# A change to a kernel

A Trainium2 kernel in Tile for eight cores. Each change is traced through the code before it is run; then its result is given, and at the end why.

## The inputs

From the reference program:

~~~python
D_MODEL = 1024
BATCH = 1
SEQ = 1024
DEPTH = 1
MIX_WIDTH = D_MODEL
DIFF_WIDTH = MIX_WIDTH // 2
RET_WIDTH = MIX_WIDTH - DIFF_WIDTH
N_DIFF_HEADS = 4
DIFF_V_DIM = DIFF_WIDTH // N_DIFF_HEADS
DIFF_QK_DIM = DIFF_V_DIM // 2
N_RET_HEADS = 4
RET_V_DIM = RET_WIDTH // N_RET_HEADS
RET_QK_DIM = RET_V_DIM // 2
DIFF_QK_COLS = N_DIFF_HEADS * 2 * DIFF_QK_DIM
RET_QK_COLS = N_RET_HEADS * RET_QK_DIM
SPLIT_SIZES = (DIFF_QK_COLS, DIFF_QK_COLS, DIFF_WIDTH, RET_QK_COLS, RET_QK_COLS, RET_WIDTH, RET_WIDTH)
SPLIT_POINTS = (512, 1024, 1536, 1792, 2048, 2560)
IN_COLS = 3072
ROPE_THETA = 500000.0
ROPE_FRACTION = 4
RET_THETA = 10000.0
Q_BLOCK = 128
RET_CHUNK = 128
N_KEYS = 128
N_EXPERTS = N_KEYS * N_KEYS
PEER_HEADS = 8
PEER_TOPK = 16
PEER_KEY_DIM = 256
PEER_TOKEN_BLOCK = 128
EPS = 1e-6
kernel_name = 'hybrid_diffattn_retnet_peer_encoder'
_drawn_inputs = setup_float32
def setup_float32(seed: int = 0) -> dict:
    key = jax.random.key(0)
    ks = jax.random.split(key, 16)
    f32 = jnp.float32
    nrm = jax.random.normal
    x = nrm(ks[0], (BATCH, SEQ, D_MODEL), f32)
    attn_norm_g = 1.0 + 0.02 * nrm(ks[1], (DEPTH, D_MODEL), f32)
    w_in = nrm(ks[2], (DEPTH, D_MODEL, IN_COLS), f32) * D_MODEL ** -0.5
    diff_lambda = 0.1 * nrm(ks[3], (DEPTH, 4, DIFF_QK_DIM), f32)
    diff_norm_g = 1.0 + 0.02 * nrm(ks[4], (DEPTH, DIFF_V_DIM), f32)
    gammas = 1.0 - jnp.exp2(-5.0 - jnp.arange(N_RET_HEADS, dtype=f32))
    base = jnp.log(-jnp.log(gammas))
    ret_log_decay = base[None, None, :] + 0.05 * nrm(ks[5], (DEPTH, 2, N_RET_HEADS), f32)
    ret_norm_g = 1.0 + 0.02 * nrm(ks[6], (DEPTH, N_RET_HEADS, RET_V_DIM), f32)
    w_out = nrm(ks[7], (DEPTH, MIX_WIDTH, D_MODEL), f32) * MIX_WIDTH ** -0.5
    ffn_norm_g = 1.0 + 0.02 * nrm(ks[8], (DEPTH, D_MODEL), f32)
    peer_w_query = nrm(ks[9], (DEPTH, D_MODEL, PEER_HEADS * PEER_KEY_DIM), f32) * D_MODEL ** -0.5
    peer_sub_keys = nrm(ks[10], (DEPTH, PEER_HEADS, 2, N_KEYS, PEER_KEY_DIM // 2), f32) * (PEER_KEY_DIM // 2) ** -0.5
    peer_u = nrm(ks[11], (DEPTH, N_EXPERTS, D_MODEL), f32) * D_MODEL ** -0.5
    peer_v = nrm(ks[12], (DEPTH, N_EXPERTS, D_MODEL), f32) * PEER_HEADS ** -0.5
    final_norm_g = 1.0 + 0.02 * nrm(ks[13], (D_MODEL,), f32)
    return {'x': x, 'attn_norm_g': attn_norm_g, 'w_in': w_in, 'diff_lambda': diff_lambda,
            'diff_norm_g': diff_norm_g, 'ret_log_decay': ret_log_decay, 'ret_norm_g': ret_norm_g,
            'w_out': w_out, 'ffn_norm_g': ffn_norm_g, 'peer_w_query': peer_w_query,
            'peer_sub_keys': peer_sub_keys, 'peer_u': peer_u, 'peer_v': peer_v,
            'final_norm_g': final_norm_g}
def setup_float32(seed=0):
    import zlib
    import numpy as np
    out = dict(_drawn_inputs(seed))
    spreads = {}
    factors = {'diff_lambda': 5.582,
     'diff_norm_g': 10.19,
     'ret_norm_g': 11.058,
     'ffn_norm_g': 7.558,
     'final_norm_g': 20.765}
    for name, (base, spread) in spreads.items():
        noise = np.random.default_rng([zlib.crc32(name.encode()), seed]).standard_normal(out[name].shape)
        drawn = base * np.exp(spread * noise) if base else spread * noise
        out[name] = __import__('jax').numpy.asarray(drawn.astype(out[name].dtype))
    for name, factor in factors.items():
        out[name] = (out[name] * factor).astype(out[name].dtype)
    return out
def setup_inputs():
    return {k: jnp.asarray(v).astype(jnp.bfloat16) for k, v in setup_float32(0).items()}
~~~

## The kernel

This version passes the check below. Parts that the changes do not touch are left out, as marked.

~~~python
import math
import ml_dtypes
import numpy as np
import concourse.bass as bass
from concourse import mybir
BF = mybir.dt.bfloat16
F32 = mybir.dt.float32
I32 = mybir.dt.int32
ALU = mybir.AluOpType
ACT = mybir.ActivationFunctionType
AX = mybir.AxisListType
RG = [list(range(8))]
PSUM = bass.MemoryType.PSUM
DRAM = bass.MemoryType.DRAM
EPS = 1e-6
PAIRS = [(a, b) for a in range(16) for b in range(16 // (a + 1))]
NPAIR = len(PAIRS)
NCH = 8
def input_shard_spec():
    e = (None, ("core_a", "core_b", "hbm"), None)
    return {"x": e, "peer_u": e, "peer_v": e}
def _tables():
    pos = np.arange(1024, dtype=np.float64)
    cos = np.ones((128, 1024))
    sin = np.zeros((128, 1024))
    perm = np.zeros((128, 128), np.float32)
    for base, half, inv in (
        (0, 8, 500000.0 ** (-np.arange(8) * 2.0 / 16)),
        (64, 32, 1.0 / (10000.0 ** np.linspace(0.0, 1.0, 32))),
    ):
        for i in range(half):
            ang = pos * np.float32(inv[i])
            for d in (base + i, base + half + i):
                cos[d] = np.cos(ang)
                sin[d] = np.sin(ang)
            perm[base + half + i, base + i] = -1.0
            perm[base + i, base + half + i] = 1.0
    core = np.zeros((8, 8), np.float32)
    for c in range(8):
        core[c, c // 2] = 1.0
        core[c, 4] = -512.0 * (c % 2)
    bf = ml_dtypes.bfloat16
    cs = np.concatenate([np.eye(128), perm, cos, sin], axis=1).astype(bf)
    row = np.concatenate([np.repeat(np.arange(128), 2), np.repeat(np.arange(16), 16)])[None].astype(bf)
    irow = np.array([list(range(128)) + [a * 16 + b for a, b in PAIRS]], np.int32)
    p = np.arange(128)
    bones = (p[:, None] // 8 == p[None] // 8).astype(np.float32)
    gsel = (np.arange(8)[:, None] == p[None] % 8).astype(bf)
    return cs, row, irow, core, bones, gsel
def kernel(tc, ins, outs):
    nc = tc.nc
    out = outs[0]
    V, S, P, T, Y = nc.vector, nc.scalar, nc.gpsimd, nc.tensor, nc.sync
    cs_np, row_np, irow_np, core_np, bones_np, gsel_np = _tables()
    cs_d = nc.inline_tensor(cs_np, name="cs_tab")
    row_d = nc.inline_tensor(row_np, name="row_tab")
    irow_d = nc.inline_tensor(irow_np, name="irow_tab")
    core_d = nc.inline_tensor(core_np, name="core_tab")
    bones_d = nc.inline_tensor(bones_np, name="bones_tab")
    gsel_d = nc.inline_tensor(gsel_np, name="gsel_tab")
    pid = nc.partition_id()
    head = pid // 2
    half = pid % 2
    w_in, x = ins["w_in"][0], ins["x"][0]
    MAN = {mybir.EngineType.PE, mybir.EngineType.DVE, mybir.EngineType.Activation}
    def after(inst, prev):
        tc.add_manual_dep(
            inst.ins, prev.ins.name, mybir.DependencyInfo(mybir.DependencyClass.Sync, mybir.DependencyReason.DATA), reason="gate"
        )
    def send(name, dst, src, kind, pat, **kw):
        with tc.collective(replica_groups=RG, shared_outs=[dst], sems=1, stream=name) as cc:
            n = cc.remote_dma_broadcast_einops(dst, src, remote_sem=cc.sems[0], **{kind: pat}, **kw)
            cc.wait_inc(cc.sems[0], n, acquire=[dst])
# ... lines 74 to 81 stand in the diff
        core = keep.tile([128, 8], F32, name="core")
        lnb = keep.tile([128, 1], F32, name="lnb")
        irow = keep.tile([128, 128 + NPAIR], I32, name="irow")
        row = keep.tile([128, 512], BF, name="row")
        bones = keep.tile([128, 128], F32, name="bones")
        gfs = keep.tile([128, 128], BF, name="gfs")
        utpool = tc.tile_pool(name="utpool", bufs=1, side="right")
        UT = utpool.__enter__().tile([128, 8, 2048], BF, name="UT")
        wq = [keep.tile([128, 8, 256], BF, name=f"wq{h}") for h in range(8)]
        skT = keep.tile([128, 16, 128], BF, name="skT")
        xown = keep.tile([128, 1024], BF, name="xown")
        xm = keep.tile([128, 1024], F32, name="xm")
        xnT = keep.tile([128, 8, 128], BF, name="xnT")
        st = keep.tile([128, 16], F32, name="st")
        V.memset(lnb[:], math.log(0.125))
        S.activation(st[:, 0:1], lnb[:], ACT.Exp)
        nh = keep.tile([128, 1], F32, name="nh")
        V.memset(nh[:], -0.5)
        def powr(y, v):
            P.tensor_tensor(y, v, nh[:], ALU.pow)
        with (
            tc.tile_pool(name="ph1", bufs=1) as p1,
            tc.tile_pool(name="ph1b", bufs=2) as p1b,
            tc.tile_pool(name="ustage", bufs=6) as ust,
        ):
            Y.dma_start(out=xown[:], in_=x[:, :])
            wqk = p1.tile([128, 8, 2, 128], BF, name="wqk")
            wv = p1.tile([128, 8, 320], BF, name="wv")
            def wload(dst, col, n):
                return Y.dma_start(out=dst, in_=w_in[:, bass.ds(col, n)].rearrange("(t p) c -> p t c", p=128))
            gat = p1.tile([128, 16], BF, name="gat")
            Y.dma_start(out=cs[:], in_=cs_d[:, 0:256])
            Y.dma_start(out=gat[:, 0:8], in_=ins["attn_norm_g"][0].rearrange("(t p) -> p t", p=128))
            wload(wqk[:, :, 1, 0:64], pid * 64 + 512, 64)
            wload(wqk[:, :, 1, 64:128], head * 64 + 1792, 64)
            wload(wqk[:, :, 0, 0:64], pid * 64, 64)
            wload(wqk[:, :, 0, 64:128], head * 64 + 1536, 64)
            cst = p1.tile([128, 2048], BF, name="cst")
            cosT, sinT = cst[:, 0:1024], cst[:, 1024:2048]
            Y.dma_start(out=cst[:], in_=cs_d[:, 256:2304])
            Y.dma_start(out=core[:], in_=core_d[bass.ds(pid, 1), :].partition_broadcast(128))
            ld = p1.tile([128, 8], BF, name="ld")
            lamp = p1.tile([128, 256], BF, name="lamp")
            Y.dma_start(out=ld[:], in_=ins["ret_log_decay"].rearrange("a d h -> a (d h)").partition_broadcast(128))
            Y.dma_start(out=lamp[:], in_=ins["diff_lambda"].rearrange("a d h -> a (d h)").partition_broadcast(128))
            with tc.manual_schedule(engines=MAN):
                gatf = p1.tile([128, 8], F32, name="gatf")
                V.tensor_copy(gatf[:], gat[:, 0:8])
                jk0 = p1b.tile([128, 512], BF, name="raw")
                jk1 = p1b.tile([128, 512], BF, name="u1")
                S.activation(jk0[:], xown[:, 0:512], ACT.Square, accum_out=st[:, 0:1])
                V.tensor_tensor_reduce(jk1[:], xown[:, 512:1024], xown[:, 512:1024], 1.0, 1024 * EPS, ALU.mult, ALU.add, st[:, 1:2])
                V.tensor_scalar(st[:, 2:3], st[:, 0:1], st[:, 1:2], 1.0 / 1024, ALU.add, ALU.mult)
                powr(st[:, 3:4], st[:, 2:3])
                h = p1.tile([128, 1024], BF, name="h")
                V.tensor_scalar(h[:], xown[:], st[:, 3:4], None, ALU.mult)
                ps = psm.tile([128, 8, 128], BF, name="sm")
                for k in range(8):
                    T.transpose(ps[:, k, :], h[:, k * 128 : (k + 1) * 128], ident)
                xT = p1.tile([128, 8, 128], BF, name="xT")
                V.tensor_tensor(xT[:, 0:5], ps[:, 0:5], gatf[:, 0:5, None].to_broadcast([128, 5, 128]), ALU.mult)
                for k in range(5, 8):
                    S.activation(xT[:, k], ps[:, k], ACT.Copy, scale=gatf[:, k : k + 1])
                hT = keep.tile([128, 8, 8, 128], BF, name="hT", tag="xe")
                send("h", hT[:].rearrange("p r k t -> p r (k t)"), xT[:].rearrange("p k t -> p (k t)"), "repeat", "R p f -> S p R f")
                W = 1408
                ldf = p1.tile([128, 8], F32, name="ldf")
                S.activation(ldf[:], ld[:], ACT.Exp)
                tmp8 = p1.tile([128, 2, 4], F32, name="tmp8")
                V.tensor_tensor(tmp8[:], ldf[:].rearrange("p (d h) -> p d h", d=2), core[:, None, 0:4].to_broadcast([128, 2, 4]), ALU.mult)
                lgs = p1.tile([128, 2], F32, name="lgs")
                V.reduce_sum(lgs[:], tmp8[:], axis=AX.X)
                V.tensor_scalar(lgs[:, 0:1], lgs[:, 0:1], -1.0, None, ALU.mult)
                delta_t = p1b.tile([128, 2048], F32, name="pt")
                e1_t = p1b.tile([128, 2048], F32, name="pt")
                delta, e1 = delta_t[:, 0:W], e1_t[:, 0:W]
                P.iota(delta, [[1, W]], base=-384, channel_multiplier=-1, allow_small_or_imprecise_dtypes=True)
                V.tensor_scalar(e1, delta, core[:, 4:5], lgs[:, 0:1], ALU.add, ALU.mult)
                V.tensor_scalar(delta, delta, core[:, 4:5], lgs[:, 1:2], ALU.add, ALU.mult)
                V.tensor_tensor(e1, e1, delta, ALU.min)
                D = p1.tile([128, W], BF, name="D")
                S.activation(D[:], e1, ACT.Exp, bias=lnb[:])
                lprod = p1.tile([128, 2, 64], F32, name="lprod")
                lv = lamp[:].rearrange("p (i j d) -> p i j d", i=2, j=2)
                V.tensor_tensor(lprod[:], lv[:, :, 0], lv[:, :, 1], ALU.mult)
                lam2 = p1.tile([128, 2], F32, name="lam2")
                V.reduce_sum(lam2[:], lprod[:], axis=AX.X)
                S.activation(lam2[:], lam2[:], ACT.Exp)
                nlam = p1.tile([128, 1], F32, name="nlam")
                V.tensor_tensor(nlam[:], lam2[:, 1:2], lam2[:, 0:1], ALU.subtract)
                lam_init = 0.8 - 0.6 * math.exp(0.0)
                V.tensor_scalar(nlam[:], nlam[:], -lam_init, None, ALU.add)
            qd = p1.tile([65, 1024], BF, name="qd")
# ... lines 175 to 201 stand in the diff
                after(Y.dma_start(out=out, in_=in_), gate)
            for dst, col, n in ((wv[:, :, 0:64], pid * 64 + 2560, 64), (wv[:, :, 64:192], head * 128 + 2048, 128), (wv[:, :, 192:320], head * 128 + 1024, 128)):
                after(wload(dst, col, n), gate)
            for j in range(6):
                ut = ust.tile([128, 1024], BF, name="ut")
                gdma(ut[:], u_in[j * 128 : (j + 1) * 128, :])
                utiles.append(ut)
            wo = p1.tile([128, 8, 1024], BF, name="wo")
            for i in range(2):
                gdma(wo[:, i * 4 : i * 4 + 4], ins["w_out"][0][i * 512 : i * 512 + 512].rearrange("(t p) c -> p t c", p=128))
            gdma(gat[:, 8:9], ins["diff_norm_g"].rearrange("a v -> v a"))
            gdma(gat[:, 12:16], ins["ret_norm_g"][0].rearrange("h v -> v h"))
            gffb = p1.tile([128, 1024], BF, name="gffb")
            gdma(gffb[:], ins["ffn_norm_g"][0][None, :].partition_broadcast(128))
            gdma(irow[:], irow_d[:, :].partition_broadcast(128))
            gdma(row[:], row_d[:, :].partition_broadcast(128))
            gdma(bones[:], bones_d[:, :])
            gsl = p1.tile([8, 256], BF, name="gsl")
            gdma(gsl[:, 0:128], gsel_d[:, :])
            gdma(gsl[:, 128:256], ins["final_norm_g"].rearrange("(g n) -> g n", g=8))
            for hh in range(8):
                gdma(wq[hh][:], ins["peer_w_query"][0][:, hh * 256 : hh * 256 + 256].rearrange("(t p) c -> p t c", p=128))
            sk = p1.tile([128, 16, 128], BF, name="sk", tag="wqk")
            gdma(sk[:], ins["peer_sub_keys"][0].rearrange("h p n d -> n (h p) d"))
            for j in range(6, 16):
                ut = ust.tile([128, 1024], BF, name="ut")
                gdma(ut[:], u_in[j * 128 : (j + 1) * 128, :])
# ... lines 229 to 315 stand in the diff
            rv4 = rcv[:].rearrange("p (h m) f -> p h m f", m=2)
            mixt = p1.tile([128, 2048], BF, name="mixt", tag="cst")
            mix = mixt[:, 0:1024].rearrange("p (k t) -> p k t", k=8)
            mixT = mixt[:, 1024:2048].rearrange("p (k t) -> p k t", k=8)
            av = p1.tile([128, 4, 128], F32, name="av")
            ro = p1.tile([128, 4, 128], F32, name="ro")
            rstat = p1.tile([128, 4, 2], F32, name="rstat")
            vv = p1.tile([128, 8], F32, name="vv")
            rr = p1.tile([128, 8], F32, name="rr")
            ssa = p1.tile([128, 4], F32, name="ssa")
            xn = p1.tile([128, 1024], BF, name="xn", tag="h")
            nh4 = nh[:].to_broadcast([128, 4])
# ... lines 328 to 341 stand in the diff
                    V.bn_aggr(rstat[:, hh], bs[:])
                P.tensor_scalar(vv[:, 0:4], ssa[:], 1.0 / 128, EPS, ALU.mult, ALU.add)
                P.tensor_tensor(rr[:, 0:4], vv[:, 0:4], nh4, ALU.pow)
                V.tensor_scalar(vv[:, 4:8], rstat[:, :, 1], EPS, None, ALU.add)
                P.tensor_tensor(rr[:, 4:8], vv[:, 4:8], nh4, ALU.pow)
                for hh in range(4):
                    S.activation(mix[:, hh], av[:, hh], ACT.Copy, scale=rr[:, hh : hh + 1])
                ps = psm.tile([128, 4, 128], BF, name="sm")
                for k in range(4):
                    T.transpose(ps[:, k], mix[:, k], ident)
                for k in range(4):
                    S.activation(mixT[:, k], ps[:, k], ACT.Copy, scale=gmf[:, k : k + 1])
                for hh in range(4):
                    V.tensor_scalar(mix[:, 4 + hh], ro[:, hh], rstat[:, hh, 0:1], rr[:, 4 + hh : 5 + hh], ALU.subtract, ALU.mult)
                V.tensor_tensor(
                    mix[:, 4:8].rearrange("p h (m f) -> p h m f", m=2), mix[:, 4:8].rearrange("p h (m f) -> p h m f", m=2), rv4[:, :, :, 256:320], ALU.mult
                )
                psx = pbig.tile([128, 1024], F32, name="big")
                def wout(n, k):
                    T.matmul(psx[:, n * 512 : n * 512 + 512], lhsT=mixT[:, k], rhs=wo[:, k, n * 512 : n * 512 + 512], start=k == 0, stop=k == 7)
                ps = psm.tile([128, 4, 128], BF, name="sm")
# ... lines 363 to 368 stand in the diff
                for n in range(2):
                    for k in range(4, 8):
                        wout(n, k)
                    V.tensor_tensor(xm[:, n * 512 : n * 512 + 512], psx[:, n * 512 : n * 512 + 512], xown[:, n * 512 : n * 512 + 512], ALU.add)
                    if n == 0:
                        jk = p1b.tile([128, 512], BF, name="raw")
                        S.activation(jk[:], xm[:, 0:512], ACT.Square, accum_out=st[:, 4:5])
                jk = p1b.tile([128, 512], BF, name="u1")
# ... lines 377 to 383 stand in the diff
                for n in range(2):
                    ps = psm.tile([128, 4, 128], BF, name="sm")
                    for k in range(4):
                        T.transpose(ps[:, k], xn[:, (n * 4 + k) * 128 : (n * 4 + k + 1) * 128], ident)
                    (S.copy if n == 0 else V.tensor_copy)(xnT[:, n * 4 : n * 4 + 4], ps[:])
            xe = keep.tile([128, 8, 8, 128], BF, name="xe", tag="xe")
            send("x", xe[:].rearrange("p r k t -> p r (k t)"), xnT[:].rearrange("p k t -> p (k t)"), "repeat", "R p f -> S p R f")
            for g in range(2):
                ps = psm.tile([128, 8, 128], BF, name="sm")
                for k in range(8):
                    T.transpose(ps[:, k], sk[:, g * 8 + k], ident)
                S.copy(skT[:, g * 8 : g * 8 + 8], ps[:])
# ... lines 396 to 403 stand in the diff
        ):
            sE = p2.tile([128, 16, 128], F32, name="sE")
            for g in range(4):
                ps = psm.tile([128, 4, 128], F32, name="sm")
                for i in range(4):
                    hp = g * 4 + i
                    for k in range(8):
                        T.matmul(ps[:, i], lhsT=wq[hp // 2][:, k, hp % 2 * 128 : hp % 2 * 128 + 128], rhs=xnT[:, k], start=k == 0, stop=k == 7)
                qs = p2b.tile([128, 4, 128], BF, name="qs")
                S.copy(qs[:], ps[:])
                ps = psm.tile([128, 4, 128], F32, name="sm")
                for i in range(4):
                    T.matmul(ps[:, i], lhsT=qs[:, i], rhs=skT[:, g * 4 + i], start=True, stop=True)
                V.scalar_tensor_tensor(
                    sE[:, g * 4 : g * 4 + 4].bitcast(I32), ps[:].bitcast(I32), -128, lane[:, None, :].to_broadcast([128, 4, 128]), ALU.bitwise_and, ALU.bitwise_or
                )
            v16 = p2.tile([128, 8, 2, 16], F32, name="v16")
            for t in range(8):
                for p in range(2):
                    sx = p2b.tile([128, 128], F32, name="sx")
                    V.max(v16[:, t, p, 0:8], sE[:, t * 2 + p])
                    V.match_replace(sx[:], v16[:, t, p, 0:8], sE[:, t * 2 + p], -3e38)
                    V.max(v16[:, t, p, 8:16], sx[:])
            idx = p2.tile([128, 8, 2, 16], I32, name="idx")
            V.tensor_scalar(idx[:], v16[:].bitcast(I32), 127, None, ALU.bitwise_and)
            idxf = p2.tile([128, 8, 2, 16], BF, name="idxf")
            V.tensor_copy(idxf[:], idx[:])
            cand = p2.tile([128, 8, NPAIR], F32, name="cand")
            off = 0
            for a in range(5):
                nb = 16 // (a + 1)
                V.tensor_tensor(cand[:, :, off : off + nb], v16[:, :, 1, 0:nb], v16[:, :, 0, a : a + 1].to_broadcast([128, 8, nb]), ALU.add)
                off += nb
            V.tensor_tensor(
                cand[:, :, off : off + 6].rearrange("p h (a b) -> p h a b", b=2),
                v16[:, :, 1, None, 0:2].to_broadcast([128, 8, 3, 2]), v16[:, :, 0, 5:8, None].to_broadcast([128, 8, 3, 2]), ALU.add,
            )
            off += 6
            V.tensor_tensor(cand[:, :, off : off + 8], v16[:, :, 0, 8:16], v16[:, :, 1, 0:1].to_broadcast([128, 8, 8]), ALU.add)
            V.scalar_tensor_tensor(cand[:].bitcast(I32), cand[:].bitcast(I32), -256, code[:, None, :].to_broadcast([128, 8, NPAIR]), ALU.bitwise_and, ALU.bitwise_or)
            g16 = p2.tile([128, 8, 16], F32, name="g16")
            for t in range(8):
                cx = p2b.tile([128, NPAIR], F32, name="cx")
                V.max(g16[:, t, 0:8], cand[:, t])
                V.match_replace(cx[:], g16[:, t, 0:8], cand[:, t], -3e38)
                V.max(g16[:, t, 8:16], cx[:])
            sel = p2.tile([128, 3, 8, 16], BF, name="sel")
            ge = p2.tile([128, 8, 16], F32, name="ge")
            V.tensor_tensor(ge[:], g16[:], g16[:, :, 0:1].to_broadcast([128, 8, 16]), ALU.subtract)
            S.activation(ge[:], ge[:], ACT.Exp)
            gs = p2.tile([128, 8], F32, name="gs")
            V.reduce_sum(gs[:], ge[:], axis=AX.X)
            V.reciprocal(gs[:], gs[:])
            V.tensor_tensor(sel[:, 2], ge[:], gs[:, :, None].to_broadcast([128, 8, 16]), ALU.mult)
            ab = p2.tile([128, 2, 8, 16], I32, name="ab")
            V.tensor_scalar(ab[:, 0], g16[:].bitcast(I32), 0xF0, 4, ALU.bitwise_and, ALU.logical_shift_right)
            V.tensor_scalar(ab[:, 1], g16[:].bitcast(I32), 15, None, ALU.bitwise_and)
            abf = p2.tile([128, 2, 8, 16], BF, name="abf")
            V.tensor_copy(abf[:], ab[:])
            r16 = rep16.rearrange("p (a b) -> p a b", b=16)
            for p in range(2):
                oh = p2.tile([128, 8, 16, 16], BF, name="oh")
                V.tensor_tensor(oh[:], abf[:, p, :, None, :].to_broadcast([128, 8, 16, 16]), r16[:, None].to_broadcast([128, 8, 16, 16]), ALU.is_equal)
                V.tensor_tensor(oh[:], oh[:], idxf[:, :, p, :, None].to_broadcast([128, 8, 16, 16]), ALU.mult)
                w = 8
                while w > 1:
                    V.tensor_tensor(oh[:, :, 0:w], oh[:, :, 0:w], oh[:, :, w : 2 * w], ALU.add)
                    w //= 2
                V.tensor_tensor(sel[:, p], oh[:, :, 0], oh[:, :, 1], ALU.add)
            selT = p2.tile([128, 3, 128], BF, name="selT")
            ps = psm.tile([128, 3, 128], BF, name="sm")
            for a in range(3):
                T.transpose(ps[:, a], sel[:, a].rearrange("p h k -> p (h k)"), ident)
            V.tensor_copy(selT[:], ps[:])
            rep2v = rep2.rearrange("p (a b) -> p a b", b=2)
            grs = []
            for c in range(NCH):
                tok = slice(c * 16, c * 16 + 16)
                A = p2b.tile([128, 8, 128, 2], BF, name="A")
                B = p2b.tile([128, 8, 128, 2], BF, name="B")
                rb = rep2v[:, None].to_broadcast([128, 8, 128, 2])
                def tokb(a):
                    return selT[:, a, tok].rearrange("p (t u) -> p t u", u=2)[:, :, None, :].to_broadcast([128, 8, 128, 2])
                V.tensor_tensor(A[:], rb, tokb(0), ALU.is_equal)
                V.tensor_tensor(B[:], rb, tokb(1), ALU.is_equal)
                V.tensor_tensor(B[:], B[:], tokb(2), ALU.mult)
                Gs = p2b.tile([128, 128, 16], BF, name="Gs")
                for q in range(4):
                    ps = psm.tile([128, 4, 128], F32, name="sm")
                    for i in range(4):
                        t = q * 4 + i
                        T.matmul(ps[:, i], lhsT=B[:, t // 2, :, t % 2], rhs=A[:, t // 2, :, t % 2], start=True, stop=True)
                    S.copy(Gs[:, :, q * 4 : q * 4 + 4].rearrange("p i t -> p t i"), ps[:])
                Gr = keep.tile([128, 8, 256], BF, name=f"Gr{c}", tag=f"wq{c}")
                send(f"g{c % 2}", Gr[:], Gs[:].rearrange("p (s i) t -> p s (i t)", s=8), "rearrange", "R p S f -> S p R f")
                grs.append(Gr)
            H = p2.tile([128, 16, 8, 128], BF, name="H")
            gate2 = None
            for j in range(16):
                ps = pbig.tile([128, 1024], F32, name="big")
                for n in range(2):
                    for k in range(8):
                        mm = T.matmul(ps[:, n * 512 : n * 512 + 512], lhsT=UT[:, k, j * 128 : (j + 1) * 128], rhs=xe[:, n * 4 : n * 4 + 4, k, :], start=k == 0, stop=k == 7)
                        gate2 = gate2 or mm
                S.activation(H[:, j].rearrange("p r t -> p (r t)"), ps[:], ACT.Gelu)
# ... lines 509 to 511 left out
            after(Y.dma_start(out=xmd[:], in_=xm[:]), gate2)
            for j in range(0, 16, 2):
                after(Y.dma_start(out=vsb[:, j : j + 2], in_=v_in[:, j : j + 2]), gate2)
            utpool.__exit__(None, None, None)
            with (
                tc.tile_pool(name="ph3", bufs=1, side="right", reuse_waits="tile") as p3,
                tc.tile_pool(name="ph3b", bufs=2, side="right", reuse_waits="tile") as p3b,
            ):
                xms = p3.tile([128, 8, 128], F32, name="xms")
                Y.dma_start(out=xms[:], in_=xmd[:].rearrange("(c t) (g n) -> (t g) c n", c=8, g=8))
                for c in range(NCH):
                    Gr = grs[c]
                    GH = p3b.tile([128, 16, 8, 16], BF, name="GH")
                    V.tensor_tensor(GH[:], Gr[:].rearrange("p r (j t) -> p j r t", t=16), H[:, :, :, c * 16 : c * 16 + 16], ALU.mult)
                    ps = pbig.tile([128, 1024], F32, name="big")
                    for n in range(2):
                        for j in range(16):
                            T.matmul(ps[:, n * 512 : n * 512 + 512], lhsT=GH[:, j].rearrange("p r t -> p (r t)"), rhs=vsb[:, j, n * 512 : n * 512 + 512], start=j == 0, stop=j == 15)
                    yp = p3b.tile([128, 1024], BF, name="yp")
                    S.copy(yp[:, 0:512], ps[:, 0:512])
                    V.tensor_copy(yp[:, 512:1024], ps[:, 512:1024])
                    yr = p3b.tile([128, 8, 128], BF, name="yr")
                    send(f"y{c % 2}", yr[:], yp[:], "rearrange", "R (S p) (g n) -> S (p g) R n", sizes={"S": 8, "g": 8, "p": 16})
# ... lines 535 to 537 left out
                    V.tensor_reduce(z[:], yr[:].rearrange("p r n -> p n r"), AX.X, ALU.add)
                    V.tensor_tensor(z[:], z[:], xms[:, c], ALU.add)
                    S.activation(jk[:], z[:], ACT.Square, accum_out=sf[:, 0:1])
                    ps = psm.tile([128, 1], F32, name="sm")
                    T.matmul(ps[:], lhsT=bones[:], rhs=sf[:, 0:1], start=True, stop=True)
                    V.tensor_scalar(sf[:, 1:2], ps[:], 1.0 / 1024, EPS, ALU.mult, ALU.add)
                    powr(sf[:, 2:3], sf[:, 1:2])
                    fo = p3b.tile([128, 128], BF, name="fo")
                    V.scalar_tensor_tensor(fo[:], z[:], sf[:, 2:3], gfs[:], ALU.mult, ALU.mult)
                    fa = p3b.tile([128, 8, 128], BF, name="fa")
                    send(f"f{c % 2}", fa[:], fo[:], "repeat", "R p f -> S p R f")
                    Y.dma_start(out=out[0].rearrange("(r c t) (g n) -> c t g r n", c=8, t=16, g=8)[c].rearrange("t g r n -> (t g) r n"), in_=fa[:])
~~~

## The check

Each version is built for the chip and then run in the instruction-level simulator with its race detector on. The run must end, and the outputs must be finite and agree with the reference within bounds. A version can fail by a data race, a semaphore race, a deadlock, NaN or inf, wrong values, a read of memory that it has not written, or a refusal by the build. The simulator fills memory that was never written with NaN and refuses most reads of bytes that still belong to an earlier tile. Tile gives a tile its slot at its first write; tiles of one tag take their slots in the order in which the code first writes them, while other ready work may be reordered; a deadlock over slots is found when the kernel is built.

## Change 1, to the kernel above

~~~diff
--- before.py
+++ after.py
@@ -74,8 +74,8 @@
     with (
         tc.tile_pool(name="keep", bufs=1) as keep,
         tc.tile_pool(name="dram", bufs=1, space=DRAM) as dram,
-        tc.tile_pool(name="big", bufs=2, space=PSUM) as pbig,
-        tc.tile_pool(name="sm", bufs=4, space=PSUM) as psm,
+        tc.tile_pool(name="big", bufs=3, space=PSUM) as pbig,
+        tc.tile_pool(name="sm", bufs=2, space=PSUM) as psm,
     ):
         cs = keep.tile([128, 256], BF, name="cs")
         ident, perm = cs[:, 0:128], cs[:, 128:256]
@@ -175,27 +175,141 @@
             kd = p1.tile([65, 1024], BF, name="kd")
             qr = p1.tile([128, 1024], BF, name="qr")
             kr = p1.tile([128, 1024], BF, name="kr")
-            V.memset(kd[64:65, :], 1.0)
-            gate = None
-            for w in (1, 0):
+            P.memset(kd[64:65, :], 1.0)
+            VV = p1.tile([128, 8, 324], BF, name="VV")
+            snd = p1.tile([128, 8, 320], BF, name="snd")
+            P.memset(VV[:, :, 320:321], 1.0)
+            nmx = p1.tile([128, 8], BF, name="nmx")
+            th = p1.tile([128, 8, 64], BF, name="th")
+            krh = p1.tile([128, 512], BF, name="krh")
+            Vrh = p1.tile([128, 4, 128], BF, name="Vrh")
+            rp = p1.tile([128, 4, 1024], BF, name="rp")
+            gates = []
+            bigw = {}
+            ub = {}
+            def proj(w, hf):
+                if hf == 0:
+                    bigw[w] = pbig.tile([128, 1024], F32, name="big")
+                ps = bigw[w][:, hf * 512 : hf * 512 + 512]
+                for k in range(8):
+                    gates.append(T.matmul(ps, lhsT=wqk[:, k, w], rhs=hT[:, hf * 4 : hf * 4 + 4, k, :], start=k == 0, stop=k == 7))
+                raw = p1b.tile([128, 512], BF, name="raw")
+                S.copy(raw[:], ps)
+                sl = slice(hf * 512, hf * 512 + 512)
+                u1 = p1b.tile([128, 512], BF, name="u1")
+                u2 = p1b.tile([128, 512], BF, name="u2")
+                V.tensor_tensor(u1[:], raw[:], cosT[:, sl], ALU.mult)
+                V.tensor_tensor(u2[:], raw[:], sinT[:, sl], ALU.mult)
+                ub[w, hf] = (u1, u2)
+            def rope(w, hf):
+                u1, u2 = ub[w, hf]
+                ps2 = psm.tile([128, 512], F32, name="sm")
+                T.matmul(ps2[:], lhsT=ident, rhs=u1[:], start=True, stop=False)
+                T.matmul(ps2[:], lhsT=perm, rhs=u2[:], start=False, stop=True)
+                sl = slice(hf * 512, hf * 512 + 512)
+                dd, rr = ((qd, qr), (kd, kr))[w]
+                S.copy(dd[0:64, sl], ps2[0:64, :])
+                S.copy(rr[64:128, sl], ps2[64:128, :])
+            def vproj(t):
+                ps = psm.tile([128, 320], F32, name="sm")
+                for k in range(8):
+                    T.matmul(ps[:], lhsT=hT[:, t, k, :], rhs=wv[:, k, :], start=k == 0, stop=k == 7)
+                S.copy(VV[:, t, 0:320], ps[:])
+            def rowmax(t):
+                ps = pbig.tile([128, 1024], F32, name="big")
+                for n in range(2):
+                    T.matmul(ps[:, n * 512 : n * 512 + 512], lhsT=qd[0:64, t * 128 : (t + 1) * 128], rhs=kd[0:64, n * 512 : n * 512 + 512], start=True, stop=True)
+                V.tensor_reduce(nmx[:, t : t + 1], ps[:], AX.X, ALU.max, negate=True)
+            def maxrow(hf):
+                psr = psm.tile([1, 512], F32, name="sm")
+                for t in range(4):
+                    T.matmul(psr[:, t * 128 : (t + 1) * 128], lhsT=nmx[:, hf * 4 + t : hf * 4 + t + 1], rhs=ident, start=True, stop=True)
+                S.copy(qd[64:65, hf * 512 : hf * 512 + 512], psr[:])
+            pts = []
+            def probs(hf, kk):
+                ps = pbig.tile([128, 1024], F32, name="big")
+                for n in range(2):
+                    kt = kk * 2 + n
+                    T.matmul(ps[:, n * 512 : n * 512 + 512], lhsT=kd[:, kt * 128 : (kt + 1) * 128], rhs=qd[:, hf * 512 : hf * 512 + 512], start=True, stop=True)
+                S.activation(pts[hf][:, 2 * kk : 2 * kk + 2].rearrange("p a b -> p (a b)"), ps[:], ACT.Exp, scale=0.125)
+            def pv(hf, tp):
+                ps = psm.tile([128, 2, 132], F32, name="sm")
+                for i in range(2):
+                    for kt in range(8):
+                        T.matmul(ps[:, i, 0:129], lhsT=pts[hf][:, kt, (tp * 2 + i) * 128 : (tp * 2 + i + 1) * 128], rhs=VV[:, kt, 192:321], start=kt == 0, stop=kt == 7)
+                rs = p1b.tile([128, 2], F32, name="rs")
+                V.reciprocal(rs[:], ps[:, :, 128])
+                q0 = hf * 4 + tp * 2
+                V.tensor_tensor(snd[:, q0 : q0 + 2, 0:128], ps[:, :, 0:128], rs[:, :, None].to_broadcast([128, 2, 128]), ALU.mult)
+            def rscore(kt):
+                ps = pbig.tile([128, 1024], F32, name="big")
+                for n in range(2):
+                    T.matmul(ps[:, n * 512 : n * 512 + 512], lhsT=krh[64:128, kt * 128 : (kt + 1) * 128], rhs=qr[64:128, n * 512 : n * 512 + 512], start=True, stop=True)
+                o = 384 - kt * 128
+                V.tensor_tensor(rp[:, kt], ps[:], D[:, o : o + 1024], ALU.mult)
+            def rpv(tq):
+                ps = psm.tile([128, 4, 128], F32, name="sm")
+                for i in range(4):
+                    t = tq * 4 + i
+                    for kt in range(4):
+                        T.matmul(ps[:, i], lhsT=rp[:, kt, t * 128 : (t + 1) * 128], rhs=Vrh[:, kt], start=kt == 0, stop=kt == 3)
+                S.copy(snd[:, tq * 4 : tq * 4 + 4, 128:256], ps[:])
+            with tc.manual_schedule(engines=MAN):
+                pw = pbig.tile([128, 1024], F32, name="big")
+                for i in range(10):
+                    T.matmul(pw[:, 0:512], lhsT=ident, rhs=cst[:, 0:512], start=True, stop=True)
+                proj(1, 0)
+                proj(1, 1)
+                rope(1, 0)
+                proj(0, 0)
+                rope(1, 1)
+                proj(0, 1)
+                rope(0, 0)
+                vproj(0)
+                rope(0, 1)
+                V.tensor_copy(krh[64:128, :], kr[64:128, bass.ds(half * 512, 512)])
                 for hf in range(2):
-                    sl = slice(hf * 512, hf * 512 + 512)
-                    ps = psm.tile([128, 512], F32, name="sm")
-                    for k in range(8):
-                        mm = T.matmul(ps[:], lhsT=wqk[:, k, w], rhs=hT[:, hf * 4 : hf * 4 + 4, k, :], start=k == 0, stop=k == 7)
-                        gate = gate or mm
-                    raw = p1b.tile([128, 512], BF, name="raw")
-                    S.copy(raw[:], ps[:])
-                    u1 = p1b.tile([128, 512], BF, name="u1")
-                    u2 = p1b.tile([128, 512], BF, name="u2")
-                    V.tensor_tensor(u1[:], raw[:], cosT[:, sl], ALU.mult)
-                    V.tensor_tensor(u2[:], raw[:], sinT[:, sl], ALU.mult)
-                    ps2 = psm.tile([128, 512], F32, name="sm")
-                    T.matmul(ps2[:], lhsT=ident, rhs=u1[:], start=True, stop=False)
-                    T.matmul(ps2[:], lhsT=perm, rhs=u2[:], start=False, stop=True)
-                    dd, rr = ((qd, qr), (kd, kr))[w]
-                    S.copy(dd[0:64, sl], ps2[0:64, :])
-                    V.tensor_copy(rr[64:128, sl], ps2[64:128, :])
+                    ptt = p1b.tile([128, 8, 512], BF, name="pt")
+                    pts.append(ptt)
+                rowmax(0)
+                rowmax(1)
+                vproj(1)
+                rowmax(2)
+                vproj(2)
+                rowmax(3)
+                vproj(3)
+                maxrow(0)
+                rowmax(4)
+                probs(0, 0)
+                vproj(4)
+                rowmax(5)
+                probs(0, 1)
+                vproj(5)
+                rowmax(6)
+                probs(0, 2)
+                vproj(6)
+                rowmax(7)
+                probs(0, 3)
+                vproj(7)
+                S.activation(th[:], VV[:, :, 0:64], ACT.Tanh, scale=0.5)
+                rscore(0)
+                V.tensor_copy(Vrh[:], VV[:, bass.ds(half * 4, 4), 64:192])
+                maxrow(1)
+                pv(0, 0)
+                probs(1, 0)
+                rscore(1)
+                probs(1, 1)
+                pv(0, 1)
+                probs(1, 2)
+                rscore(2)
+                probs(1, 3)
+                rscore(3)
+                V.scalar_tensor_tensor(snd[:, :, 256:320], th[:], 1.0, VV[:, :, 0:64], ALU.add, ALU.mult)
+                pv(1, 0)
+                rpv(0)
+                pv(1, 1)
+                rpv(1)
+            gate = gates[0]
             u_in = ins["peer_u"][0]
             utiles = []
             def gdma(out, in_):
@@ -229,87 +343,12 @@
                 utiles.append(ut)
             lane, code = irow[:, 0:128], irow[:, 128:]
             rep2, rep16 = row[:, 0:256], row[:, 256:512]
-            VV = p1.tile([128, 8, 324], BF, name="VV")
-            snd = p1.tile([128, 8, 320], BF, name="snd")
-            V.memset(VV[:, :, 320:321], 1.0)
-            def vproj(t):
-                ps = psm.tile([128, 320], F32, name="sm")
-                for k in range(8):
-                    T.matmul(ps[:], lhsT=hT[:, t, k, :], rhs=wv[:, k, :], start=k == 0, stop=k == 7)
-                S.copy(VV[:, t, 0:320], ps[:])
-            nmx = p1.tile([128, 8], BF, name="nmx")
-            def rowmax(t):
-                ps = pbig.tile([128, 1024], F32, name="big")
-                for n in range(2):
-                    T.matmul(ps[:, n * 512 : n * 512 + 512], lhsT=qd[0:64, t * 128 : (t + 1) * 128], rhs=kd[0:64, n * 512 : n * 512 + 512], start=True, stop=True)
-                V.tensor_reduce(nmx[:, t : t + 1], ps[:], AX.X, ALU.max, negate=True)
-            def maxrow(hf):
-                psr = psm.tile([1, 512], F32, name="sm")
-                for t in range(4):
-                    T.matmul(psr[:, t * 128 : (t + 1) * 128], lhsT=nmx[:, hf * 4 + t : hf * 4 + t + 1], rhs=ident, start=True, stop=True)
-                V.tensor_copy(qd[64:65, hf * 512 : hf * 512 + 512], psr[:])
-            pts = []
-            def probs(hf, kk):
-                ps = pbig.tile([128, 1024], F32, name="big")
-                for n in range(2):
-                    kt = kk * 2 + n
-                    T.matmul(ps[:, n * 512 : n * 512 + 512], lhsT=kd[:, kt * 128 : (kt + 1) * 128], rhs=qd[:, hf * 512 : hf * 512 + 512], start=True, stop=True)
-                S.activation(pts[hf][:, 2 * kk : 2 * kk + 2].rearrange("p a b -> p (a b)"), ps[:], ACT.Exp, scale=0.125)
-            def pv(hf, tp):
-                ps = psm.tile([128, 2, 132], F32, name="sm")
-                for i in range(2):
-                    for kt in range(8):
-                        T.matmul(ps[:, i, 0:129], lhsT=pts[hf][:, kt, (tp * 2 + i) * 128 : (tp * 2 + i + 1) * 128], rhs=VV[:, kt, 192:321], start=kt == 0, stop=kt == 7)
-                rs = p1b.tile([128, 2], F32, name="rs")
-                V.reciprocal(rs[:], ps[:, :, 128])
-                q0 = hf * 4 + tp * 2
-                V.tensor_tensor(snd[:, q0 : q0 + 2, 0:128], ps[:, :, 0:128], rs[:, :, None].to_broadcast([128, 2, 128]), ALU.mult)
-            for hf in range(2):
-                ptt = p1b.tile([128, 8, 512], BF, name="pt")
-                pts.append(ptt)
-            for t in range(4):
-                rowmax(t)
-            maxrow(0)
-            for t in range(4):
-                probs(0, t)
-                rowmax(4 + t)
-            maxrow(1)
-            for t in range(4):
-                probs(1, t)
-            for t in range(8):
-                vproj(t)
-            th = p1.tile([128, 8, 64], BF, name="th")
-            S.activation(th[:], VV[:, :, 0:64], ACT.Tanh, scale=0.5)
-            V.scalar_tensor_tensor(snd[:, :, 256:320], th[:], 1.0, VV[:, :, 0:64], ALU.add, ALU.mult)
-            krh = p1.tile([128, 512], BF, name="krh")
-            Vrh = p1.tile([128, 4, 128], BF, name="Vrh")
-            V.tensor_copy(krh[64:128, :], kr[64:128, bass.ds(half * 512, 512)])
-            V.tensor_copy(Vrh[:], VV[:, bass.ds(half * 4, 4), 64:192])
-            rp = p1.tile([128, 4, 1024], BF, name="rp")
-            pv(0, 0)
-            pv(0, 1)
-            for kt in range(4):
-                for n in range(2):
-                    ps = psm.tile([128, 512], F32, name="sm")
-                    T.matmul(ps[:], lhsT=krh[64:128, kt * 128 : (kt + 1) * 128], rhs=qr[64:128, n * 512 : n * 512 + 512], start=True, stop=True)
-                    o = 384 - kt * 128 + n * 512
-                    V.tensor_tensor(rp[:, kt, n * 512 : n * 512 + 512], ps[:], D[:, o : o + 512], ALU.mult)
-            for tq in range(2):
-                ps = psm.tile([128, 4, 128], F32, name="sm")
-                for i in range(4):
-                    t = tq * 4 + i
-                    for kt in range(4):
-                        T.matmul(ps[:, i], lhsT=rp[:, kt, t * 128 : (t + 1) * 128], rhs=Vrh[:, kt], start=kt == 0, stop=kt == 3)
-                S.copy(snd[:, tq * 4 : tq * 4 + 4, 128:256], ps[:])
-            pv(1, 0)
-            pv(1, 1)
-            def utrans(j, eng):
-                ps = psm.tile([128, 8, 128], BF, name="sm")
-                for k in range(8):
-                    T.transpose(ps[:, k], utiles[j][:, k * 128 : (k + 1) * 128], ident)
-                (S.copy if eng is S else V.tensor_copy)(UT[:, :, j * 128 : (j + 1) * 128], ps[:])
-            for j in range(4):
-                utrans(j, S)
+            def utrans(js, eng):
+                ps = pbig.tile([128, 2, 8, 128], BF, name="big")
+                for i, j in enumerate(js):
+                    for k in range(8):
+                        T.transpose(ps[:, i, k], utiles[j][:, k * 128 : (k + 1) * 128], ident)
+                    (S.copy if eng is S else V.tensor_copy)(UT[:, :, j * 128 : (j + 1) * 128], ps[:, i])
             rcv = p1.tile([128, 8, 320], BF, name="rcv")
             send("a", rcv[:], snd[:], "rearrange", "R p S f -> S p R f")
             gmf = p1.tile([128, 8], F32, name="gmf")
@@ -328,14 +367,15 @@
             with tc.manual_schedule(engines=MAN):
                 V.tensor_scalar(gmf[:, 0:4], gat[:, 8:9].to_broadcast([128, 4]), 1.0 - lam_init, None, ALU.mult)
                 V.tensor_scalar(gmf[:, 4:8], gat[:, 12:16], 0.5, None, ALU.mult)
-                utrans(4, V)
-                utrans(5, S)
+                utrans([0], S)
+                utrans([1], V)
+                utrans([2], S)
                 V.scalar_tensor_tensor(av[:], rv4[:, :, 1, 0:128], nlam[:], rv4[:, :, 0, 0:128], ALU.mult, ALU.add)
                 for hh in range(4):
                     jk = p1b.tile([128, 512], BF, name="raw")
                     S.activation(jk[:, 0:128], av[:, hh], ACT.Square, accum_out=ssa[:, hh : hh + 1])
                 V.tensor_tensor(ro[:], rv4[:, :, 0, 128:256], rv4[:, :, 1, 128:256], ALU.add)
-                utrans(6, S)
+                utrans([3], S)
                 for hh in range(4):
                     bs = p1b.tile([128, 6], F32, name=f"bs{hh}", bufs=1)
                     V.bn_stats(bs[:], ro[:, hh])
@@ -363,6 +403,7 @@
                 for k in range(4):
                     T.transpose(ps[:, k], mix[:, 4 + k], ident)
                 V.tensor_tensor(mixT[:, 4:8], ps[:], gmf[:, 4:8, None].to_broadcast([128, 4, 128]), ALU.mult)
+                utrans([4, 5], S)
                 for n in range(2):
                     for k in range(4):
                         wout(n, k)
@@ -377,7 +418,7 @@
                 V.tensor_tensor_reduce(jk[:], xm[:, 512:1024], xm[:, 512:1024], 1.0, 1024 * EPS, ALU.mult, ALU.add, st[:, 5:6])
                 V.tensor_scalar(st[:, 6:7], st[:, 4:5], st[:, 5:6], 1.0 / 1024, ALU.add, ALU.mult)
                 powr(st[:, 7:8], st[:, 6:7])
-                utrans(7, S)
+                utrans([6], S)
                 for n in range(2):
                     sl = slice(n * 512, n * 512 + 512)
                     V.scalar_tensor_tensor(xn[:, sl], xm[:, sl], st[:, 7:8], gffb[:, sl], ALU.mult, ALU.mult)
@@ -396,8 +437,8 @@
             ps = psm.tile([128, 128], F32, name="sm")
             T.matmul(ps[:], lhsT=gsl[:, 0:128], rhs=gsl[:, 128:256], start=True, stop=True)
             S.copy(gfs[:], ps[:])
-            for j in range(8, 16):
-                utrans(j, S if j % 3 != 2 else V)
+            for j in range(7, 16):
+                utrans([j], S if j % 3 != 2 else V)
         with (
             tc.tile_pool(name="ph2", bufs=1, reuse_waits="tile") as p2,
             tc.tile_pool(name="ph2b", bufs=2, reuse_waits="tile") as p2b,
~~~

### Trace

1. Hunks in order.
   - Pools: `big` goes from 2 to 3 slots and `sm` from 4 to 2.
   - Main hunk: two memsets move to GpSimd. `VV`, `snd`, `nmx`, `th`, `krh`, `Vrh` and `rp` are allocated earlier. Projection, rope, value projection, scores and products become helpers called inside `with tc.manual_schedule(engines=MAN):`. That block now stands above `gate = gates[0]` and the gated loads.
   - Third hunk: the old attention text is deleted. `utrans` takes a list and a `big` tile, and the early `utrans` loop over 0..3 goes.
   - Later hunks: `utrans` calls are redistributed, and the tail runs over 7..15.

2. PSUM space. A `big` tile `[128, 1024]` F32 is 4096 bytes, or two banks, so three slots take six banks. An `sm` tile is at most 2048 bytes, so two slots take two. The total is eight of eight banks. The new `ps = pbig.tile([128, 2, 8, 128], BF, name="big")` is 2*8*128*2 = 4096 bytes and fits the slot, and each `ps[:, i]` is exactly one bank.

3. The moved memsets. `P.memset(kd[64:65, :], 1.0)` and `P.memset(VV[:, :, 320:321], 1.0)` write SBUF. The Trainium skill forbids GpSimd only PSUM, and both targets are `p1` tiles. The row of ones in `kd` comes before `probs` reads `kd[:, ...]`. Both are legal.

4. `big` slots at the start of the block. `pw` takes slot 0, `bigw[1]` slot 1 and `bigw[0]` slot 2. `rowmax(0)` is the fourth allocation and needs `pw` gone. `pw` has only the ten matmuls, all earlier on TensorE, so it can be released. `rowmax(1)` needs `bigw[1]`, whose readers are the two `S.copy(raw[:], ps)`, both traced earlier. No cycle there.

5. Do the rotating SBUF tiles stall? `u1` has two slots. `proj(0, 0)` makes the third one, after `rope(1, 0)` has read the first. `proj(0, 1)` makes the fourth, after `rope(1, 1)`. The call order `proj(1,0) proj(1,1) rope(1,0) proj(0,0) rope(1,1) proj(0,1)` satisfies this. The old tiles of tag `pt` are `delta_t` and `e1_t`, last read by the `D` computation in the earlier block, so both `ptt` tiles can take their slots.

6. Middle of the block, `maxrow(0)`. It needs `nmx[:, 0:4]`, written by `rowmax(0)` to `rowmax(3)`, all called above it. Its copy `S.copy(qd[64:65, ...], psr[:])` comes before `probs(0, 0)`. `maxrow(1)` stands after `rowmax(7)` and before `probs(1, 0)`. Sources are written before they are read.

7. `rscore(kt)`: the offset `o = 384 - kt * 128` runs from 384 down to 0. For kt = 0 the slice is 384..1408, exactly `W = 1408`; for kt = 3 it is 0..1024. The matmul outputs are 512 F32 columns each, one bank. In bounds.

8. Each moved read now needs its writer located.
   - `wqk` is loaded by four `wload` calls above, `cst` by `cs_d[:, 256:2304]`, and `ident` by the `cs` load.
   - `hT` arrives through `send("h", ...)`, and `D` by the `Exp` in the earlier block.
   - `vproj(t)` reads `wv[:, k, :]`. Who writes `wv`? It is allocated beside `wqk` by `wv = p1.tile([128, 8, 320], BF, name="wv")`, but the loads near it fill only `wqk`.

9. The only loads of `wv` are in
   `for dst, col, n in ((wv[:, :, 0:64], pid * 64 + 2560, 64), (wv[:, :, 64:192], ...), (wv[:, :, 192:320], ...)): after(wload(dst, col, n), gate)`.
   That loop stands after the hunk's last lines (`gate = gates[0]`, `u_in`, `utiles`, `def gdma`). Before the change, the text up to there held only the projections, and `def vproj` with its calls stood further down, below the load. Now `vproj(0)` is called between `rope(0, 0)` and `rope(0, 1)`, and `vproj(1)` to `vproj(7)` follow in the same block. All eight calls precede the loads in program order.

10. Could the dependency tracking still put the loads first? Dependencies come from tile access history in the order traced. When `T.matmul(ps[:], lhsT=hT[:, t, k, :], rhs=wv[:, k, :], ...)` is traced, `wv` has no writer, so no read-after-write edge exists. When the loads are traced afterwards, they find `vproj(0)..vproj(7)` as earlier readers, so the edge points the other way: each load must wait until those matmuls have read. `after(..., gate)` ties the load only to the first projection matmul, `gates[0]`, and puts nothing ahead of `vproj`. The block also covers TensorE through `MAN`, which orders that engine as written and adds no edge from a later DMA.

11. Consequence. The first `vproj(0)` matmul streams 320 columns of `wv` that nothing has written, on every schedule. A slot is given at the first write, and this tile has none before the read, so the access meets either a tile without a slot or NaN-filled bytes. Carried on, the values would pass through `VV[:, t, 0:320]` to `th`, `Vrh` and `pv`, and so into `snd`.

12. Remaining places.
    - `gate = gates[0]` is still the first projection matmul, as before.
    - `utrans` over 0,1,2,3,[4,5],6 and 7..15 covers all sixteen columns once. `utiles` with six staging slots are loaded in order 0..15 and freed in that order, so they agree.
    - A `utrans([j], ...)` with one entry writes and reads only `ps[:, 0]`; the other bank is left alone.
    - `utrans([4, 5], S)` sits between the `ps` of `mixT` and the second half of `wout`, while `psx` holds one `big` slot; two others remain.
    - `psm` with two slots in the tail: transpose tiles are copied out one by one, in order.

13. Weighing. Pool sizes, slot order, bounds and operand placement all close. The one failure is certain rather than schedule-dependent: `vproj` reads `wv` ahead of its only writes in program order. Forecast: the version fails on a read of memory that was never written. It might instead be reported as a builder refusal of a tile without a slot, or as NaN, but those follow from the same read.

Verdict before the run: it reads memory that it has not written, or goes out of bounds (chance of passing: 4 in 100).

### Result

The version read memory that it had not written, or went out of bounds.

~~~text
concourse.bass_interp.WorkerFailure: Worker process crashed during simulation: 1 (exit code 1), 2 (exit code 1), 3 (exit code 1), 4 (exit code 1), 5 (exit code 1), 6 (exit code 1), 7 (exit code 1), 8 (exit code 1)
Worker 1 raised RuntimeError: Attempt to read data for sbuf tensor wv_151 (id: 29) accessed memory that's uninitialized
(The other workers' errors are in this exception's `raised`, and on stderr.)
~~~

## Trying a fix

Steps 9 to 11 found it: the uninitialized `wv_151` on Worker 1 is the `wv` that `vproj` reads before its loads are traced. The loads must precede the block. Placed there they cannot use `gate`, whose matmul stands inside the block, so their gate goes.

~~~diff
--- before.py
+++ after.py
@@ -185,4 +185,6 @@
             Vrh = p1.tile([128, 4, 128], BF, name="Vrh")
             rp = p1.tile([128, 4, 1024], BF, name="rp")
+            for dst, col, n in ((wv[:, :, 0:64], pid * 64 + 2560, 64), (wv[:, :, 64:192], head * 128 + 2048, 128), (wv[:, :, 192:320], head * 128 + 1024, 128)):
+                wload(dst, col, n)
             gates = []
             bigw = {}
@@ -315,6 +317,4 @@
             def gdma(out, in_):
                 after(Y.dma_start(out=out, in_=in_), gate)
-            for dst, col, n in ((wv[:, :, 0:64], pid * 64 + 2560, 64), (wv[:, :, 64:192], head * 128 + 2048, 128), (wv[:, :, 192:320], head * 128 + 1024, 128)):
-                after(wload(dst, col, n), gate)
             for j in range(6):
                 ut = ust.tile([128, 1024], BF, name="ut")
~~~

The three loads cover columns 0 to 320 of `wv`, so every `vproj` matmul now has a traced writer and waits for it. Without the gate the loads depend on nothing, so they add no cycle, and no tile or space is added. The other moved reads have writers above the block. What remains is a second fault hidden by the first, perhaps in the slot order of `big` and `sm`, whose two slots now serve more interleaved helpers. Chance of passing: 82 in 100.

The patched version passed the check.

The run confirms that loads traced above the block cure the fault; the patched version was not run on a chip. Given up is the wait on `gates[0]`. "The loads must precede the block" is false: after `proj(1, 0)` inside it, `gates[0]` exists, and they need only precede `vproj(0)`. "The other moved reads have writers above the block" is false for what the block itself writes, such as `nmx`, `krh` and `rp`.

## Why change 1 failed

The deciding rule, that a read waits only for a write traced before it, comes from the Tile dependency tracking and the code's order. In the original kernel the load loop stood above the `vproj` calls, which protected them.

On a chip (not run), the matmuls would multiply by whatever SBUF held, so `VV` and the outputs would be wrong: real harm, not merely a checker objection.

The trace in hindsight. Steps 8 to 11 decided it. The message settles step 13's doubt: the build went through, and the simulator stopped on the read itself. The patched version passed, so the check found no second fault in the rest of the change.

Three side remarks are false. Step 12's "while `psx` holds one `big` slot" fails: `psx` is first written by `wout` after `utrans([4, 5], S)`, so it has no slot yet. Step 5's "`proj(0, 0)` makes the third one" omits `jk1`, which also has `name="u1"`; it is the fourth of that tag, and `proj(0, 1)` makes the fifth. Step 9's "held only the projections" omits the rope matmuls and the `kd` memset. None touches the verdict.

To carry over. When consumers are moved earlier in a Tile kernel, check that each input's load is still traced before its first reader; a load traced later is ordered after that reader, and a gate on another instruction does not change this.
